# A change to a kernel

A Trainium2 kernel in Tile. Each change is traced through the code before it is run; then its result is given, and at the end why.

## The inputs

From the reference program:

~~~python
D_MODEL = 1024
BATCH = 1
SEQ = 256
DEPTH = 1
CTX_LEN = 256
GRID_W = 64
EPS = 1e-6
ATT_HEADS = 8
ATT_KV_HEADS = 2
ATT_GROUP = ATT_HEADS // ATT_KV_HEADS
HEAD_DIM = 128
ROPE_PAIRS_PER_AXIS = HEAD_DIM // 4
ROPE_THETA = 10000.0
Q_BLOCK = 128
GLA_HEADS = 4
GLA_DK = 64
GLA_DV = 128
GLA_RANK = 16
GLA_TAU = 16.0
GLA_CHUNK = 64
HY_WIDTH = 512
HY_ORDER = 2
HY_BANDS = 16
HY_EMB = 1 + 2 * HY_BANDS
HY_FFN = 64
HY_DECAY_SLOW = -math.log(1e-2) / 1.5
HY_DECAY_FAST = -math.log(1e-2) / 0.3
N_EXPERTS = 16
N_GROUPS = 4
EXPERTS_PER_GROUP = N_EXPERTS // N_GROUPS
TOP_K = 2
D_EXPERT = 512
N_BRANCH = 3
ATT_Q_W = ATT_HEADS * HEAD_DIM
ATT_KV_W = ATT_KV_HEADS * HEAD_DIM
GLA_K_W = GLA_HEADS * GLA_DK
GLA_V_W = GLA_HEADS * GLA_DV
KV_SPLITS = (ATT_KV_W, ATT_KV_W, GLA_K_W, GLA_V_W, 2 * GLA_RANK)
REST_SPLITS = (ATT_Q_W, GLA_K_W, GLA_V_W, 3 * HY_WIDTH, N_BRANCH * D_MODEL)
N_KV_COLS = sum(KV_SPLITS)
N_IN = N_KV_COLS + sum(REST_SPLITS)
DEPTH_2 = 2
PLE_DIM = 256
def setup_inputs(seed=0):
    out = dict(first_inputs(seed))
    for name, value in second_inputs(seed + 1).items():
        if name != "x":
            out[name + "_2"] = value
    return out
def setup_inputs(seed=0):
    import zlib
    import numpy as np
    out = dict(_drawn_inputs(seed))
    spreads = {}
    factors = {'q_norm_g': 8.0,
     'k_norm_g': 8.0,
     'gla_ba': 8.0,
     'gla_norm_g': 5.134,
     'hy_conv_b': 4.454,
     'hy_pos_b1': 8.0,
     'hy_sin_freq': 8.0,
     'hy_pos_b2': 5.719,
     'hy_decay': 2.85,
     'ab_q_norm_2': 8.0,
     'ab_kv_norm_2': 8.0,
     'c_subln_2': 8.0,
     'ffn_conv_b_2': 8.0}
    for name, (base, spread) in spreads.items():
        noise = np.random.default_rng([zlib.crc32(name.encode()), seed]).standard_normal(out[name].shape)
        drawn = base * np.exp(spread * noise) if base else spread * noise
        out[name] = jnp.asarray(drawn.astype(out[name].dtype))
    for name, factor in factors.items():
        out[name] = (out[name] * factor).astype(out[name].dtype)
    return out
~~~

## The kernel

This version passes the check below. Parts that the changes do not touch are left out, as marked.

~~~python
import math
from contextlib import ExitStack
import numpy as np
import concourse.bass as bass
import concourse.tile as tile
from concourse import mybir
F32 = mybir.dt.float32
F32R = mybir.dt.float32r
I32 = mybir.dt.int32
AF = mybir.ActivationFunctionType
OP = mybir.AluOpType
AX = mybir.AxisListType.X
# ... lines 13 to 34 left out
    same = (s // 64) == (t // 64)
# ... lines 36 to 50 left out
    one["slots"] = np.tile(np.arange(64)[None, :] / 16 + 1, (128, 1))
# ... lines 52 to 89 left out
    cols, groups, at, n = {}, {}, [], 0
# ... lines 91 to 179 left out
    for i in range(2):
        for k in ("ln_mix", "ln_ffn"):
            out[f"{k}_gb{i}"] = np.ascontiguousarray(np.concatenate([I[f"{k}_g_2"][i], I[f"{k}_b_2"][i]]))[None]
    return {k: np.ascontiguousarray(v) for k, v in out.items()}
PAR = [("c", 16), ("b_mod1", 16), ("norm1_g", 8), ("conv_w", 36), ("conv_b", 12), ("router_w", 128), ("subln", 1)]
for _i in range(2):
    PAR += [(f"fconv_w{_i}", 66), (f"fconv_b{_i}", 22)]
ROW_A = [("kg", 128), ("kgs", 128), ("qg", 128), ("qgs", 128)]
ROW_R = [("router_b", 16)]
ROW_B = [("ab_q_g", 384), ("ab_kv_g", 256)]
def offsets(spec):
    out, n = {}, 0
    for k, w in spec:
        out[k] = slice(n, n + w)
        n += w
    return out, n
PCOLS, NPAR = offsets(PAR)
ROWS = {"row_a": offsets(ROW_A), "row_r": offsets(ROW_R), "row_b": offsets(ROW_B)}
C_ORDER = ((0, 0), (0, 1), (1, 0), (0, 2), (1, 1), (0, 3), (1, 2), (1, 3))
def stream_order():
    o = []
    def add(name, lo, hi, kt, cols, cut="k"):
        for i in range(lo, hi):
            o.append((name, i, kt, cols, cut))
    add("mod1", 0, 8, 1, 2048, None)
    add("w_aq", 0, 4, 4, 512)
    add("w_kv", 0, 2, 4, 512)
    add("w_gkq", 0, 2, 4, 512)
    add("w_gv", 0, 2, 4, 512)
    add("w_ga", 0, 1, 8, 32, "")
    m2 = 0
    def mod2():
        nonlocal m2
        add("mod2", m2, m2 + 1, 1, 2048, None)
        m2 += 1
    for b in range(3):
        for j in range(4):
            add("w_brg", 4 * (2 - b) + j, 4 * (2 - b) + j + 1, 8, 256, "c")
            if (b, j) in MOD2_BRG:
                mod2()
            if b == 1 and j == 1:
                add("w_gog", 0, 2, 4, 512)
        if b == 0:
            add("w_hyu", 0, 6, 8, 256, "c")
        for j in range(2 if b else 4):
            if b:
                add("w_br_gla" if b == 1 else "w_br_hy", j, j + 1, 4, 512, "c")
            else:
                add("w_br_att", j, j + 1, 8, 256, "c")
            if (b, j) in MOD2_BR:
                mod2()
    for q in range(4):
        add("w_out", q, q + 1, 2, 1024, None if q in WHOLE else "c")
    for e in range(N_EXP):
        add("moe_gu", 4 * e, 4 * e + 4, 2, 1024, None)
        if e > 1 and e % 2 == 0 or e == N_EXP - 1:
            g = (e - 1) // 2
            for i in (0, 2, 1, 3):
                add("moe_down", 4 * g + i, 4 * g + i + 1, 2, 1024, None)
    add("ab_c", 0, 4, 4, 336)
    add("ab_a", 0, 2, 4, 512)
    add("ab_q", 0, 2, 3, 384, "3")
    add("ab_kv", 0, 1, 2, 1024)
    add("ab_a", 2, 6, 4, 512)
    add("ab_out", 2, 4, 2, 1024, "c")
    add("ab_out", 0, 2, 2, 1024, "c")
    for i in range(2):
        if i:
            for w, n in C_ORDER:
                if w:
                    add("c_v", n, n + 1, 8, 256)
                else:
                    add("c_qk", 2 * n, 2 * n + 2, 4, 512)
            add("c_out", 0, 4, 2, 1024, "c")
        add(f"ple_proj{i}", 0, 1, 2, 1024)
        for j in range(11):
            add(f"ffn_gate{i}", j, j + 1, 8, 256, "c")
            add(f"ffn_up{i}", j, j + 1, 8, 256, "c")
            if j in range(1, 9):
                add(f"ffn_down{i}", j - 1, j, 2, 1024)
        add(f"ffn_down{i}", 8, 11, 2, 1024)
        add(f"ple_gate{i}", 0, 4, 4, 512)
    return o
# ... lines 263 to 269 stand in the diff
AHEAD = {None: 3, "last": 5}
MOD2_BRG = {(b, j) for b in range(3) for j in range(4) if (b, j) < (2, 2)}
MOD2_BR = {(b, j) for b in range(2) for j in range(2 if b else 4)}
NEAR = 4
WHOLE = {1, 3}
class Clocked:
    now = {"P": 0.0, "S": 0.0, "V": 0.0}
    there, last, table = {}, 0.0, None
    def __init__(self, engine, kind):
        self.engine, self.kind = engine, kind
    def __getattr__(self, name):
        f = getattr(self.engine, name)
        if "dma" in name:
            return f
        def call(*args, **kw):
            aps = [x for x in (*args, *kw.values()) if hasattr(x, "tensor") and hasattr(x, "shape")]
            k = self.kind
            n = math.prod(aps[0].shape[1:])
            if k == "P":
                fast = len(aps) > 2 and aps[2].dtype == F32R and n >= 256
                cost = n / 2400 * (1 if fast else 4)
            else:
                if "in_" in kw or len(aps) > 1:
                    n = max(n, math.prod(aps[1].shape[1:]))
                cost = (0.07 + n / 960 if k == "V" else 0.06 + n / 1150) + (0.18 if "accum_out" in kw else 0)
                if k == "S" and args[2] not in (Clocked.table, AF.Copy, AF.Identity, AF.Square, AF.Abs):
                    Clocked.table = args[2]
                    cost += 1.3
            t = Clocked.now[k]
            for x in aps[1:]:
                at, by = Clocked.there.get(x.tensor.name, (0, k))
                t = max(t, at + (0.0 if k == by == "P" else 0.13))
            t += cost
            Clocked.now[k] = t
            Clocked.there[aps[0].tensor.name] = (t, k)
            if k != "P":
                Clocked.last = max(Clocked.last, t)
            return f(*args, **kw)
        return call
class Side:
    def __init__(self):
        self.jobs = []
    def add(self, gen, beside=None):
        self.jobs.append([gen, max(Clocked.now["S"], Clocked.now["V"]) + 0.15, beside])
        return gen
    def next(self):
        a = self.jobs[:2]
        return a[1] if len(a) > 1 and a[1][2] is a[0][0] and a[1][1] < a[0][1] else a[0]
    def step(self, job=None):
        job = job or self.next()
        Clocked.last = 0.0
        wait = next(job[0], self)
        if wait is self:
            self.jobs.remove(job)
        elif wait:
            job[1] = Clocked.now["P"] + wait
        else:
            job[1] = Clocked.last + 0.15
    def tick(self):
        if self.jobs and Clocked.now["P"] >= self.next()[1]:
            self.step()
    def finish(self, g):
        while any(j[0] is g for j in self.jobs):
            self.step(next((j for j in self.jobs[:2] if j[0] is g and j[2] is self.jobs[0][0]), None))
def program(ctx, tc, A, out, dump=None):
    nc = tc.nc
    dump = dump or (lambda *a: None)
    ctx.enter_context(tc.manual_schedule())
    sb = ctx.enter_context(tc.tile_pool(name="sb", bufs=1))
    pp = ctx.enter_context(tc.tile_pool(name="pp", bufs=8, space=PSUM))
    V, S, G, P = nc.vector, nc.scalar, nc.gpsimd, nc.tensor
    V, S, P = Clocked(V, "V"), Clocked(S, "S"), Clocked(P, "P")
    Clocked.now.update(P=0.0, S=0.0, V=0.0)
    Clocked.there.clear()
    uid = [0]
    def T(shape, name, dt=F32, tag=None):
        n = 4
        for s in shape[1:]:
            n *= s
        if tag is None:
            for t, lim in (("us", 128), ("uh", 512), ("u1", 1024), ("u2", 2048), ("u4", 4096), ("u8", 8192)):
# ... lines 351 to 354 left out
        t = sb.tile(list(shape), dt, tag=tag, bufs=BUFS.get(tag, 1), name=f"{name}{uid[0]}")
# ... lines 356 to 364 left out
        t = pp.tile([128, 512], F32, tag="ps", bufs=8, name=f"{name}{uid[0]}")
        return t
    def mm3(ps, aH, aL, bH, bL, start, stop):
        P.matmul(ps, aH, bH, start=start, stop=False)
        P.matmul(ps, aH, bL, start=False, stop=False)
        P.matmul(ps, aL, bH, start=False, stop=stop)
# ... lines 371 to 375 left out
    def rsqrt(v, n, tag="us"):
# ... lines 377 to 399 left out
    def load(depth=None):
        at = order[pieces[min(pos["take"], len(pieces) - 1)][0]]
        at = "last" if at[0][:8] == "ffn_down" and at[1] >= LAST else at[0]
        while pos["raw"] < len(order):
            i = pos["raw"]
            name, b, kt, cols, _ = order[i]
            if len(raws) >= (depth or (RAW_MOE + 2 if at[:3] == name[:3] == "moe" else RAW.get(at, RAW[None]))):
                break
            if len(raws) >= RAW_MOE + 2:
                raws[i] = [T([128, cols], "raw", tag="u4") for _ in range(kt)]
                for k, t in enumerate(raws[i]):
                    nc.sync.dma_start(t, A[name][b][:, k * cols:k * cols + cols])
            else:
                t = T([128, kt, cols], "raw", tag="u8")
                nc.sync.dma_start(t.rearrange("p k c -> p (k c)"), A[name][b])
                raws[i] = t if name[:3] != "moe" else [t[:, k] for k in range(kt)]
            pos["raw"] += 1
# ... lines 417 to 422 left out
    def stream(depth=0):
        load()
        here = pieces[min(pos["take"], len(pieces) - 1)][0]
        depth = depth or ahead_of(*order[here][:2])
        while order[here][0] not in ("mod1", "moe_gu", "moe_down") and pos["split"] < len(pieces) and len(halves) <= depth:
# ... lines 428 to 431 left out
            if cut is not None:
# ... lines 433 to 442 left out
                if u == n - 1:
                    raws.pop(i)
                    load()
# ... lines 446 to 454 left out
        ps = {m: PS() for m in mts}
        at, n, kept = 0, nk * cut, []
# ... lines 457 to 482 left out
        ps = {(n, m): PS() for n in range(2) for m in range(2)}
# ... lines 484 to 517 left out
    def load_consts(g, eng):
        sp = CSPAN[g]
        t = T([128, sp.stop - sp.start], "c_" + g, tag={"base": "c_base", "win": "u4"}.get(g))
# ... lines 521 to 532 left out
    fl = {k: T(shape, k, tag=tag) for k, shape, tag in (
        ("pos_w1", [33, 64], "uh"), ("pos_v", [64, 3], "us"), ("pos_w2", [64, 64], "uh"), ("decay", [128, 512], None),
# ... lines 535 to 551 left out
    load(4)
# ... lines 553 to 641 left out
        ps = PS()
# ... lines 643 to 717 left out
    mods = T([128, 16, 2], "mods", tag="us")
    V.tensor_tensor(mods.rearrange("p (j c) s -> p j c s", c=4), psm.rearrange("p (c j s) -> p j c s", c=4, j=4)[:, :, :, 0:2],
                    Pc("b_mod1").rearrange("p (j c) -> p j c", c=4).unsqueeze(3).to_broadcast([128, 4, 4, 2]), op=OP.add)
    amod = T([128, 8, 2], "amod", tag="us")
# ... lines 722 to 895 left out
    ps = PS()
# ... lines 897 to 900 left out
    def gla():
        load_consts("gla", S)
        gain = T([128, 128], "gain", tag="uh")
        S.dma_start(gain, bcast(A["gla_g"], 128))
        wa = T([33, 512], "wa", tag="u2")
# ... lines 906 to 940 left out
        ps = PS()
# ... lines 942 to 1156 left out
    def mod_block(i):
# ... lines 1158 to 1164 left out
        if k == 4:
            st["bm"] = bm = T([128, 512], "bm", tag="u4")
# ... lines 1167 to 1186 left out
    def mod_spread(rows):
# ... lines 1188 to 1200 left out
        if len(mod2) == 2:
# ... lines 1202 to 1205 left out
            st["shifted"] = T([128, 16], "shifted", tag="uh")
# ... lines 1207 to 1226 left out
        if br == "hy":
            xt = T([128, 2, D], "x")
            G.dma_start(xt, A["x"].rearrange("(m p) d -> p m d", p=128))
            mH, mL = T2([128, 8, 256], "m")
        per = 2 if br == "att" else 4
        for i in range(8 // per):
            for j, ps in enumerate(feat_block("w_br_" + br, i, ys, per // 2)):
                c = slice(per * i + 2 * j, per * i + 2 * j + 2)
                p2 = ps.rearrange("p (a t) -> p a t", a=2)
                V.tensor_tensor(g[:, c], p2, g[:, c], op=OP.mult)
                if br != "att":
                    V.tensor_tensor(msum[:, c], msum[:, c], g[:, c], op=OP.add)
                if br == "hy" and 2 * i + j not in WHOLE:
                    split(mH[:, c], mL[:, c], msum[:, c])
            side.tick()
            if (2 - b, i) in MOD2_BR:
                mod_block(n_mod)
                n_mod += 1
        if br == "att":
            msum = g
    dump("mH", mH)
    def lin_sq(name, xs, evac, before=(), quarters=(0, 1, 2, 3), whole=None):
        ps = {(m, n): PS() for m in range(2) for n in range(2)}
        kept = []
        def go(m, n, q, w):
            for k in range(2):
                first, last = q == quarters[0] and k == 0, q == quarters[3] and k == 1
                if whole and q in WHOLE:
                    P.matmul(ps[m, n], whole(2 * q + k, m), w[:, k, n * 512:n * 512 + 512], start=first, stop=last)
                else:
                    h, l = xs(2 * q + k, m)
                    mm3(ps[m, n], h, l, w[0][:, k], w[1][:, k], first, last)
            side.tick()
        for i, q in enumerate(quarters):
            if q in before:
                before[q]()
            if i == 2 and "prepare" in st:
                st.pop("prepare")()
            for n in range(2):
                if n == 0 or not (whole and q in WHOLE):
                    block = take(name, q, n)
                w = (n, q, block)
                go(0, *w)
                if i:
                    kept.append(w)
                else:
                    go(1, *w)
                if i == 3:
                    evac(0, n, ps[0, n])
        for n in range(2):
            for w in kept:
                if w[0] == n:
                    go(1, *w)
            evac(1, n, ps[1, n])
    load_row("row_r", G)
    posi = T([128, 2], "posi", I32)
    G.dma_start(posi, A["pos"])
    lp = T([128, 256], "lamv")
    G.dma_start(lp, bcast(A["lam"], 256))
    g2n = T([128, D], "g2n")
    G.dma_start(g2n, bcast(A["norm2_g"], D))
    rb = T([128, N_EXP], "rb")
    V.tensor_scalar(rb, Rc("router_b"), 0.5, None, op0=OP.add)
    def spread():
        for _ in spreads[1]:
            pass
        V.scalar_tensor_tensor(mod2[2], mod2[2], 1.0, g2n, op0=OP.add, op1=OP.mult)
    x1 = T([128, 2, D], "x1")
    h2s, rs, turned = {}, {}, []
    def ev_out(m, n, ps):
        gate1, shift2, scale2, _ = mod2
        if m and not n:
            turned.extend(turned_half(h2s[0][0], k4) for k4 in range(2))
        c = slice(n * 512, n * 512 + 512)
        if n == 0:
            h2s[m] = T([128, D], "h2"), T([128, 2], "ss2")
        h, ss = h2s[m]
        V.tensor_tensor(x1[:, m, c], ps, gate1[:, c], op=OP.mult)
        V.tensor_tensor(x1[:, m, c], x1[:, m, c], xt[:, m, c], op=OP.add)
        j = T([128, 512], "junk2")
# ... lines 1307 to 1313 stand in the diff
            return
        V.tensor_tensor(ss[:, 0:1], ss[:, 0:1], ss[:, 1:2], op=OP.add)
        rs[m] = rsqrt1(ss[:, 0:1], 1e-6, D)
    def normed2(m, ns=(0, 1)):
        h = h2s[m][0] if 0 in ns else h2s[m]
        h2s[m] = h
        for n in ns:
            c = slice(n * 512, n * 512 + 512)
            V.scalar_tensor_tensor(h[:, c], h[:, c], rs[m], mod2[1][:, c], op0=OP.mult, op1=OP.add)
    pa = [{}, {}]
    def residual(i):
        m, n = divmod(i, 2)
        pa[m][n] = PS("pa")
        P.matmul(pa[m][n], ident, x1[:, m, n * 512:n * 512 + 512], start=True, stop=False)
    psr = PS()
    lin_sq("w_out", xs_of((mH, mL)), ev_out, {3: spread}, whole=lambda k, m: msum[:, k, m * 128:m * 128 + 128])
    engines = [mybir.EngineType.PE, mybir.EngineType.DVE, mybir.EngineType.Activation, mybir.EngineType.SP]
    tc.mark_branch_hint_location("full", "LikelyTaken", engines=engines)
    for k4 in range(2):
        turned.append(turned_half(h2s[1][0], k4))
        if not k4:
            logits(turned, psr[:, 0:16], True, False)
            residual(0)
    logits(turned[2:], psr[:, 16:32], False, True)
    normed2(1, (0,))
    for i in range(1, 3):
        residual(i)
    gate2 = mod2[3]
    dump("x1", x1)
    E3 = [128, 2, N_EXP]
    def R(shape, name):
        return T(shape, name, tag="us")
    sg = R(E3, "scores")
    for m in range(2):
        V.scalar_tensor_tensor(sg[:, m], psr[:, m * 16:m * 16 + 16], rs[m], st["shifted"], op0=OP.mult, op1=OP.add)
    S.activation(sg, sg, AF.Tanh, scale=0.5)
    normed2(1, (1,))
    sel = R(E3, "sel")
    V.scalar_tensor_tensor(sel, sg, 0.5, rb.unsqueeze(1).to_broadcast(E3), op0=OP.mult, op1=OP.add)
    def ahead(v, count):
        n = v.shape[1]
        shape = [128, n, 4, 4]
        a, b = T(shape, "ge"), T(shape, "gt")
        other, own = v.unsqueeze(2).to_broadcast(shape), v.unsqueeze(3).to_broadcast(shape)
        V.tensor_tensor(a, other, own, op=OP.is_gt)
        V.tensor_tensor(b, other, own, op=OP.is_ge)
        V.copy_predicated(a, C("tri").bitcast(I32).rearrange("p (i j) -> p i j", i=4).unsqueeze(1).to_broadcast(shape), b)
        V.tensor_reduce(count, a, axis=AX, op=OP.add)
    cnt = R([128, 8, 4], "cnt")
    s4 = sel.rearrange("p m (g e) -> p (m g) e", e=4)
    ahead(s4, cnt)
    top = R([128, 8, 4], "top")
    V.scalar_tensor_tensor(top, cnt, 1.5, s4, op0=OP.is_lt, op1=OP.mult)
    gs, cg2 = R([128, 8], "gs"), R([128, 8], "cg")
    V.tensor_reduce(gs, top, axis=AX, op=OP.add)
    ahead(gs.rearrange("p (m g) -> p m g", g=4), cg2.rearrange("p (m g) -> p m g", g=4))
    V.tensor_scalar(cnt, cnt, 1.5, None, op0=OP.is_lt)
    mask = R(E3, "mask")
    V.scalar_tensor_tensor(mask.rearrange("p m (g e) -> p (m g) e", e=4), cg2.unsqueeze(2).to_broadcast([128, 8, 4]), 0.5, cnt,
                           op0=OP.is_lt, op1=OP.mult)
    ps = PS()
    mf = mask.rearrange("p m e -> p (m e)")
    P.matmul(ps[:, 0:32], C("up"), mf, start=True, stop=False)
    P.matmul(ps[:, 16:32], C("ones16"), mask[:, 0], start=False, stop=False)
# ... lines 1378 to 1384 stand in the diff
    V.tensor_scalar(most_i, most, 16.0, None, op0=OP.mult)
    rank = R(E3, "rank")
    V.scalar_tensor_tensor(rank.rearrange("p m e -> p (m e)"), ps[:, :32], 1.0, mf, op0=OP.add, op1=OP.mult)
    grouped = {}
    def gather(g):
        dp = T([128, 2, 2, 64], "dp")
        shape = [128, 2, 2, 64]
        V.tensor_tensor(dp, rank[:, :, 2 * g:2 * g + 2].unsqueeze(3).to_broadcast(shape),
                        C("slots").unsqueeze(1).unsqueeze(1).to_broadcast(shape), op=OP.is_equal)
        d = dp.rearrange("p m a s -> p m (a s)")
        yield
        xg = T([128, 8, 2, 64], "xg")
        grouped[g] = xg,
        for k4 in range(2):
            ps = PS()
            for m in range(2):
                for k in range(4):
                    c = slice((k4 * 4 + k) * 128, (k4 * 4 + k) * 128 + 128)
                    P.matmul(ps[:, k * 128:k * 128 + 128], h2s[m][:, c], d[:, m], start=m + k == 0, stop=m + k == 4)
            p4 = ps.rearrange("p (k a s) -> p k a s", k=4, a=2)
            if k4:
                V.tensor_copy(xg[:, 4:], p4)
            else:
                S.activation(xg[:, :4], p4, AF.Copy)
            yield
        ps = PS()
        for m in range(2):
            P.transpose(ps[:, m * 128:m * 128 + 128], d[:, m], ident)
        for a in range(2):
            for m in range(2):
                P.matmul(ps[a * 64:a * 64 + 64, 256:257], d[:, m, a * 64:a * 64 + 64], kept[:, m, 2 * g + a:2 * g + a + 1], start=m == 0, stop=m == 1)
        back, gsl = T([128, 256], "back", F32R), T([128, 1], "gsl")
        S.activation(back, ps[:, :256], AF.Copy)
        V.tensor_copy(gsl, ps[:, 256:257])
        grouped[g] = (xg, back, gsl)
    first = gather(0)
    next(first)
    def weights():
        g, den = R(E3, "gates"), R([128, 2], "den")
        V.tensor_scalar(g, sg, 0.5, 0.5, op0=OP.mult, op1=OP.add)
        V.tensor_tensor(g, mask, g, op=OP.mult)
        V.tensor_reduce(den, g, axis=AX, op=OP.add)
        V.reciprocal(den, den)
        V.tensor_tensor(g, g, den.unsqueeze(2).to_broadcast(E3), op=OP.mult)
        return g
    full = nc.values_load(most_i[0:1, 0:1], min_val=0, max_val=N)
    with tc.If(full > CAP, label="full"):
        gates = weights()
        fT = [h2s[m] for m in range(2)]
        fw = [T([128, 512], "full") for _ in range(2)]
        gu = {(q, m): PS("full") for q in range(2) for m in range(2)}
        hfs, hts = (lambda t: (t[:, 0], t[:, 1]))(T([128, 2, 512], "full")), [T([128, 512], "full") for _ in range(2)]
        turn = [0]
        for m in range(2):
            for k4 in range(2):
                for k in range(4):
                    P.transpose(gu[k4, m][:, k * 128:k * 128 + 128], h2s[m][:, (4 * k4 + k) * 128:(4 * k4 + k) * 128 + 128], ident)
                S.activation(fT[m][:, 512 * k4:512 * k4 + 512], gu[k4, m], AF.Copy)
        for e in range(N_EXP):
            def fetch(k, i, q):
                t = fw[turn[0] % 2]
                turn[0] += 1
                b, c = i // 2, i % 2 * 2 + q
                if k == "down" and b % 2 and e > N_EXP - 3:
                    b, c = 2 * (N_EXP - 2 + q) + 1, e % 2 * 2 + i % 2
                nc.sync.dma_start(t, A["moe_" + k][b, :, c * 512:c * 512 + 512])
                return t
            for k in range(8):
                for q in range(2):
                    w = fetch("gu", 8 * e + k, q)
                    for m in range(2):
                        P.matmul(gu[q, m], fT[m][:, k * 128:k * 128 + 128], w, start=k == 0, stop=k == 7)
            for m in range(2):
                hf, ht, ps = hfs[m], hts[m], gu[0, m]
                S.activation(hf, ps, AF.Silu)
                V.tensor_tensor(hf, hf, gu[1, m], op=OP.mult)
                V.tensor_scalar(hf, hf, gates[:, m, e:e + 1], None, op0=OP.mult)
                for k in range(4):
                    P.transpose(ps[:, k * 128:k * 128 + 128], hf[:, k * 128:k * 128 + 128], ident)
                S.activation(ht, ps, AF.Copy)
# ... lines 1465 to 1481 left out
    def load_p(i):
        st["pt"] = pt = T([128, 2, 256], "pt", tag="u4")
# ... lines 1484 to 1500 left out
        ps = PS()
# ... lines 1502 to 1512 left out
        ps = [PS(), PS()]
# ... lines 1514 to 1544 left out
    for w, n in (("a", 8), ("b", 16)):
        ang = T([128, 2, n], "ang", tag="us")
# ... lines 1547 to 1549 left out
        k = T([128, 2 * n], "rk", tag="us")
# ... lines 1551 to 1556 left out
        c2, s2 = (lambda t: (t[:, 0], t[:, 1]))(T([128, 2, 2, 2, n], "c2", tag="uh"))
# ... lines 1558 to 1565 left out
    pr = T([128, 2, 64], "lamp", tag="u1")
# ... lines 1567 to 1577 left out
        ps = PS()
# ... lines 1579 to 1625 left out
    def rope2(v, w, m, nh):
        c2, s2 = rot[w]
        n = c2.shape[3]
        t = T([128, nh, 2, n], "rp", tag="u1")
# ... lines 1630 to 1640 left out
    def diagonal(r):
        n = r.shape[1]
        d = T([128, n, 128], "diag", tag="u1")
# ... lines 1644 to 1657 left out
        for ps in banks:
# ... lines 1659 to 1662 left out
        ps = PS()
# ... lines 1664 to 1715 left out
    def mixer_ab(x, evac):
# ... lines 1717 to 1777 left out
        ps = {(m, n): PS() for m in range(2) for n in range(2)}
# ... lines 1779 to 1792 left out
        def attention_b():
            bT = {}
            def turned(p):
                bT[p] = T([96, 2, 2, 256], "bT", tag="u8")
# ... lines 1797 to 2007 left out
~~~

## The check

Each version is built for the chip and then run in the instruction-level simulator with its race detector on. The run must end, and the outputs must be finite and agree with the reference within bounds. A version can fail by a data race, a semaphore race, a deadlock, NaN or inf, wrong values, a read of memory that it has not written, or a refusal by the build. The simulator fills memory that was never written with NaN and refuses most reads of bytes that still belong to an earlier tile. Tile gives a tile its slot at its first write; tiles of one tag take their slots in the order in which the code first writes them, while other ready work may be reordered; a deadlock over slots is found when the kernel is built.

## Change 1, to the kernel above

~~~diff
--- before.py
+++ after.py
@@ -263,7 +263,7 @@
 BUFS = {"u8": 19, "u4": 8, "u2": 6, "u1": 4, "uh": 4, "us": 7}
 LAST = 8
 RAW = {None: 3, "last": 2, "mod1": 8, "moe_gu": 9, "moe_down": 9}
-RAW_MOE = 17
+RAW_MOE = 16
 STEPS2 = (1, 1, 1, 0)
 STEPS1 = (1, 2, 2, 0, 0, 1, 0, 2)
 PIECES = {"k": 2, "c": 2, "3": 3, "": 1}
@@ -1307,7 +1307,7 @@
         S.activation(j, x1[:, m, c], AF.Square, accum_out=ss[:, n:n + 1])
         V.tensor_tensor(h[:, c], x1[:, m, c], scale2[:, c], op=OP.mult)
         if m and n:
-            load(RAW_MOE - 2)
+            load(15)
         if not n:
             if m:
                 normed2(0)
@@ -1378,7 +1378,7 @@
     P.matmul(ps[:, 32:48], C("ones16"), mask[:, 0], start=False, stop=False)
     P.matmul(ps[:, 32:48], C("ones16"), mask[:, 1], start=False, stop=True)
     residual(3)
-    load(RAW_MOE + 2 + 1)
+    load(RAW_MOE + 2 + 2)
     most = R([128, 1], "most")
     V.tensor_reduce(most, ps[:, 32:48], axis=AX, op=OP.max)
     most_i = T([128, 1], "mosti", I32, tag="us")
~~~

### Trace

1. Hunks in order.
- `RAW_MOE = 17` becomes 16. It sets the break depth in `load` for moe entries and the `u8`/`u4` switch point, both `RAW_MOE + 2`, now 18 instead of 19.
- `load(RAW_MOE - 2)` becomes `load(15)`, in `ev_out`.
- `load(RAW_MOE + 2 + 1)` becomes `load(RAW_MOE + 2 + 2)`, after `residual(3)`. The tags touched are `u8` (19 slots) and `u4` (8 slots).

2. `load(15)`: the old argument was 17 - 2 = 15, the same number. All fifteen tiles stay below the switch point, so they take `u8` tiles exactly as before. This hunk changes nothing.

3. `load(20)`: the old argument was 17 + 2 + 1 = 20 and the new one is 16 + 2 + 2 = 20, so the same entries are fetched. The split differs. Entries with `len(raws)` 15 to 17 take `u8`. Entries at 18 and 19 satisfy `len(raws) >= RAW_MOE + 2` and take `[T([128, cols], "raw", tag="u4") for _ in range(kt)]`, with kt = 2. That makes four `u4` tiles, where two existed before.

4. Are the bytes still right? Each `u4` tile is [128, 1024] fp32, 4096 bytes. The DMA reads `A[name][b][:, k * cols:k * cols + cols]`, columns 0..1023 and 1024..2047. The `u8` form gives moe consumers `[t[:, k] for k in range(kt)]`, the same two [128, 1024] views. Values and shapes agree.

5. `u8` pressure: before, 19 raws filled all 19 slots, so the last one waited for `x1` (8192 bytes) to be released after `residual(3)`. Now there are 18 raws and one slot is spare. A later moe load sees `len(raws) >= 18` and breaks. It loads only at 17 or fewer, so it takes `u8`. At most 18 are held, so this side loosens.

6. Which entries sit in `u4`, and for how long? `stream_order` gives gu 0-3, 4-7 and 8-11 as entries 0-11. At e = 2 down 0, 2, 1, 3 are entries 12-15. Then gu 12-15 are entries 16-19. Entries 18 and 19 are gu 14 and 15, used by expert 3. Their four slots stay taken through experts 0, 1 and 2 and the first downs.

7. `u4` tiles alive beside them: `h2s[0]` and `h2s[1]` ([128, D], 4096 bytes) are read by every `gather`. `gate2 = mod2[3]` is a row kept for later. Its sibling `mod2[2]` is combined with the [128, D] tile `g2n`, so 4096 bytes is its apparent size, although its allocation is not printed. That is 3 + 4 = 7 of 8. `g2n`, gate1, shift2 and scale2 have had their last printed uses by `normed2(1, (1,))`.

8. Inside `tc.If`: `hfs` is T([128, 2, 512]), 4096 bytes, `u4`, the eighth. `fw` and `hts` are 2048 bytes each, `u2`. `fT` reuses `h2s`. The branch just fits, with nothing to spare.

9. The ordinary path: `xg = T([128, 8, 2, 64], "xg")` is 8*2*64*4 = 4096 bytes, `u4`. `xg` of group 0 takes the eighth slot and is read by experts 0 and 1. Is a second `xg` written while the first is alive? `gather` is a generator with yields between its copies, a shape made for running beside other work. The driving loop is left out. With two alive the demand is 3 + 4 + 2 = 9 against 8; the old version needed 7.

10. What would a ninth tile wait for? The copy `S.activation(xg[:, :4], p4, AF.Copy)` of group 1 would need group 0's `xg` released, or expert 3's raws read. The kernel enters `tc.manual_schedule()`, so each engine's instructions keep the order in which the code writes them, and any evacuation of expert 0 or 1 placed behind that copy is held. Four PSUM banks are held by `pa`, leaving four. PE then stops for a free bank before group 0's last read, which closes a cycle. Any 4096-byte expert output tile before expert 3 would press on the same slot.

11. Races or unwritten reads: every new tile gets its DMA before use, and Tile generates the waits and slot releases. PSUM is untouched, as are matmul flags. The branch test `most_i` does not depend on the loads.

12. Weighing: arithmetic, shapes and `u8` are sound. The riskiest change is the pair of extra long-lived `u4` tiles, which cut free slots from three to one through experts 0-2. The printed lines fit at exactly 8, and an overlapped gather exceeds that. The deciding expert loop is not printed, so this is a likelihood: a slot deadlock found at build is somewhat more probable than a pass.

Verdict before the run: it deadlocks (chance of passing: 42 in 100).

### Result

The version deadlocked.

~~~text
DeadlockException: Deadlock detected!
Tile xg717_5939 (needed by I-5949, InstActivation from kernel.py::307) is waiting for a slot of tag 'u4' of pool 'sb' (bufs=8); all of that tag's slots are held by h2621_4033, h2632_4083, mod2618_4021, raw675_4227, raw676_4228, raw677_4231, raw678_4232, xg694_5830.
Tile ps726_5987 (needed by I-5988, InstMatmult from kernel.py::307) is waiting for a slot of tag 'ps' of pool 'pp' (bufs=8); all of that tag's slots are held by pa654_4164, pa657_4182, pa658_4184, pa671_4219, ps718_5940, ps719_5950, ps721_5957, ps723_5973.
Tile raw739_6045 (needed by I-6046, InstDMACopy from kernel.py::414) is waiting for a slot of tag 'u8' of pool 'sb' (bufs=19); all of that tag's slots are held by raw641_4117, raw642_4119, raw643_4121, raw644_4123, raw645_4125, raw646_4127, raw647_4129, raw648_4131, raw672_4221, raw673_4223, raw674_4225, raw715_5931, raw720_5951, raw722_5967, raw725_5981, raw729_5998, raw732_6007, raw734_6015, raw736_6028.
If the tiles on a line above must be live at the same time, raise bufs= for their tag or give some of them another tag.
  line 2005, in kernel: build(nc, arrays)
  line 1998, in build: with tile.TileContext(nc) as tc, ExitStack() as ctx:
~~~

## Trying a fix

Step 9 found it: xg717 is the ninth u4 tile beside h2621, h2632, mod2618, xg694 and the four halves raw675 to raw678. `load(RAW_MOE + 2 + 2)` added a second pair; one pair must go, without returning the spare u8 slot.

~~~diff
--- before.py
+++ after.py
@@ -1379,5 +1379,5 @@
     P.matmul(ps[:, 32:48], C("ones16"), mask[:, 1], start=False, stop=True)
     residual(3)
-    load(RAW_MOE + 2 + 2)
+    load(RAW_MOE + 2 + 1)
     most = R([128, 1], "most")
     V.tensor_reduce(most, ps[:, 32:48], axis=AX, op=OP.max)
~~~

The call now stops at 19 entries: 18 in u8 and one as two u4 tiles. Three long-lived tiles, that pair and two xg make 7 of 8, the demand before the change. Entry 19 comes later through `load` at 17 held raws, into u8, where 18 raws at most face 19 slots. No space is added. The left-out expert loop could still order some slot wait badly, but both tags are no tighter than in the passing version. Chance of passing: 87 in 100.

The patched version passed the check.

The pass confirms that one pair fewer in `u4` removes the deadlock; the patched version was not run on a chip. The patch cures the fault and keeps `RAW_MOE = 16`. It gives up the twentieth entry fetched at this call, so that line's expression is back to its old form and 19 entries are asked for, not the old 20. `load(15)` alone proves nothing: it keeps the old number. The later load order rests on left-out lines. The try's "18 raws at most face 19 slots" takes `len(raws)` for a count of held slots, as step 5 did; it is no bound on the `u8` slots, and the message shows all 19 taken.

## Why change 1 failed

The rule is slot arithmetic per tag: `load` sends an entry to two `u4` tiles once `len(raws) >= RAW_MOE + 2`, so the switch point and the call's depth together set the count in `u4`. Before the change, 17 + 2 left only one of 20 entries there. Holding one pair and not two left a slot for the second gather's `xg`. The message shows the tag's holders and the waiting activation; that their readers wait on the newcomer is inferred from the stall.

On a chip. The build stops while the instructions are being ordered, so no program exists and nothing reaches a chip.

The trace in hindsight. Steps 9 and 10 decided it. The message confirms both of their counts, and mod2618 among the held names bears out step 7's estimate that `mod2[3]` is a `u4` tile.

Step 5 is false in "At most 18 are held, so this side loosens". `len(raws)` counts unpopped entries in program order, not slots. The message lists 8 + 3 + 8 = 19 held `u8` tiles, the full tag, and raw739 waiting. That line follows from the stall and is no second fault: the patched version passes with the same 19 slots. Step 5's wait for `x1` was a guess.

Steps 9 and 10 rested on left-out lines: whether gathers overlap experts, and the order of evacuations. The overlap is settled by xg694 and xg717 together; the exact queue order stays likely.

To carry over. When a prefetch switch point between two tags moves, recount the slots of the tag that receives the tiles, over every tile of that tag that can be alive at once (here the long-lived rows, the prefetched tiles and two overlapped gather outputs), even when the number of entries fetched is unchanged.
